# Transformer block: sparse attention and gated recurrence, mixed, then gated feed-forward

A Trainium2 kernel in Tile, and a series of changes to it. Each change is traced through the code, then its result is given.

Projections run as three matmuls on high and low parts of each operand (`mm3`), accumulate in PSUM, and leave through ScalarE and VectorE to SBUF, and some by DMA on to DRAM scratch such as `Qd`, `Kd`, `Vd` and `Id`. A recurrence over `HH` heads builds a forget gate from a tanh, takes its log, scans it, and carries 128 by 128 states. Attention runs per pair of `kv` and `qt`: `unit` computes compressed scores in `pc`, a window branch and a selected branch, each normalised by row sums kept in `sm`, and accumulates all three in the bank `pv`. The two results are mixed, projected, normalised and passed through a gated feed-forward stage that uses fewer block products. Tile pools with tags give out the slots, and dependencies tracked on each tile order the engines and DMAs.

## The inputs

The reference program's inputs, by name, type and shape:

~~~text
x: float32 [1, 1024, 1024]
positions: int32 [1, 1024]
w_in: float32 [1, 1024, 8752]
hg_lb_logits: float32 [2, 1024]
hg_norm_g: float32 [1, 128]
cmp_k_pos: float32 [1, 32, 64]
cmp_k_w1: float32 [1, 2048, 256]
cmp_k_b1: float32 [1, 256]
cmp_k_w2: float32 [1, 256, 64]
cmp_k_b2: float32 [1, 64]
cmp_v_pos: float32 [1, 32, 64]
cmp_v_w1: float32 [1, 2048, 256]
cmp_v_b1: float32 [1, 256]
cmp_v_w2: float32 [1, 256, 64]
cmp_v_b2: float32 [1, 64]
w_up_hg: float32 [1, 1024, 1024]
w_up_nsa: float32 [1, 1024, 1024]
w_o: float32 [1, 1024, 1024]
ln1_g: float32 [1, 1024]
ln1_b: float32 [1, 1024]
w_ffn_gate: float32 [1, 1024, 2816]
w_ffn_up: float32 [1, 1024, 2816]
w_ffn_down: float32 [1, 2816, 1024]
ln2_g: float32 [1, 1024]
ln2_b: float32 [1, 1024]
~~~

## The kernel

This version passes the check below. Parts that the changes do not touch are left out, as marked.

~~~python
import itertools
import math
from contextlib import ExitStack, nullcontext
import numpy as np
import concourse.bass as bass
import concourse.tile as tile
from concourse import mybir
F32 = mybir.dt.float32
F32R = mybir.dt.float32r
I32 = mybir.dt.int32
AF = mybir.ActivationFunctionType
OP = mybir.AluOpType
AX = mybir.AxisListType
S = 1024
D = 1024
KT = D // 128
ST = S // 128
KV = 4
G = 4
HD = 64
HH = 8
FF = 2816
FT = FF // 128
ALPHA = 2.0 ** 0.25
NEG = -1e30
LN_EPS = 1e-5
RMS_EPS = 1e-6
FORCE = 1000.0
EARLY = 10
TWO_PI = 2.0 * math.pi
A_ID, A_ON, A_IF, A_HF, A_N = 0, 128, 192, 193, 195
C_WB = 0
C_CB = C_WB + 128
C_CM = C_WB + 640
C_FB = C_CM + 120
C_RS = C_FB + 128
C_HM = C_RS + 256
C_N = C_HM + 128
def constant_tables():
# ... lines 40 to 44 left out
    a[:, A_IF] = np.tile((10000.0 ** (-np.arange(32) / 32)).astype(np.float32), 4)
# ... lines 46 to 62 left out
def rope_columns(width):
    c = np.arange(width).reshape(-1, 4, 2, 32)
    return c.transpose(0, 2, 1, 3).reshape(-1)
OFF = dict(zip(
# ... lines 67 to 71 left out
    def add(name, idx):
        for n, c in enumerate(np.asarray(idx).reshape(-1, 256)):
            pairs.append(c)
            names.append((name, n))
# ... lines 76 to 85 left out
PAIR_COLS, PAIRS, SINGLE_COLS = column_order()
SINGLES = {n: 8 * j for j, n in enumerate(("hq", "hf", "hg", "ga", "gb"))}
def body(tc, xT, xS, pos, csa, csb, wA, wB, wG, lbl, normg, kpos, kw1, kb1, kw2, kb2, vpos, vw1, vb1,
# ... lines 89 to 92 left out
    def copy(eng, o, i):
        if eng == "act":
            nc.scalar.copy(o, i)
        elif eng == "dve":
            nc.vector.tensor_copy(o, i)
        else:
            nc.gpsimd.tensor_copy(o, i)
    def sub(eng, o, a, b):
        e = nc.vector if eng == "dve" else nc.gpsimd
        e.tensor_tensor(o, a, b, op=OP.subtract)
    def split(hi, lo, src, e1="act", e2="dve"):
        copy(e1, hi, src)
        sub(e2, lo, src, hi.bitcast(F32))
    def dma(o, i):
        o, i = (t.bitcast(F32) if t.dtype == F32R else t for t in (o, i))
        nc.sync.dma_start(o, i)
    def dmo(o, i):
        o, i = (t.bitcast(F32) if t.dtype == F32R else t for t in (o, i))
        nc.sync.dma_start(o, i)
    def mm3(ps, ah, al, bh, bl, start, stop):
        nc.tensor.matmul(ps, ah, bh, start=start, stop=False)
        nc.tensor.matmul(ps, ah, bl, start=False, stop=False)
        nc.tensor.matmul(ps, al, bh, start=False, stop=stop)
    with ctx:
        const = ctx.enter_context(tc.tile_pool(name="const", bufs=1))
        dram = ctx.enter_context(tc.tile_pool(name="dram", bufs=1, space=bass.MemoryType.DRAM))
        ca = const.tile([128, A_N], F32, name="ca")
        ident = ca[:, A_ID:A_ID + 128]
        powc = const.tile([128, 1], F32, name="powc")
        nc.vector.memset(powc, -0.5)
        Qd = dram.tile([KV, 4, 128, S], F32, name="Qd")
        Kd = dram.tile([2, 4, 128, S], F32, name="Kd")
        Vd = dram.tile([8, 128, ST, 128], F32, name="Vd")
        Rd = dram.tile([2, 2, 128, 2, 512], F32, name="Rd")
        Id = dram.tile([HH, 128, ST, 128], F32, name="Id")
        Gd = dram.tile([2, 8, 128, S], F32, name="Gd")
        Md = dram.tile([8, 128, S], F32, name="Md")
        Ad = dram.tile([8, 128, S], F32, name="Ad")
        Bd = dram.tile([KV, G, HD, S], F32, name="Bd")
        Bf = Bd.rearrange("k g d s -> (k g d) s")
        Hd = dram.tile([ST, 128, D], F32, name="Hd")
        Td = dram.tile([FT, 128, S], F32, name="Td")
        Sd = dram.tile([EARLY, 128, 512], F32, name="Sd")
        pk = ExitStack()
        kc_ = pk.enter_context(tc.tile_pool(name="kc_", bufs=1))
        gates = kc_.tile([128, ST, 48], F32, name="gates")
        KC = kc_.tile([128, 2, KV * 64], F32R, name="KC")
        VC = kc_.tile([128, KV, 128], F32R, name="VC")
        px = ExitStack()
        xp = px.enter_context(tc.tile_pool(name="xp", bufs=1, side="right"))
        xh = xp.tile([128, KT, S], F32R, name="xh")
        xl = xp.tile([128, KT, S], F32R, name="xl")
        def chunk(pool, src, n, e1="act", e2="dve", raw=2):
            w = pool.tile([128, KT, n], F32, name="w", bufs=raw)
            dma(w, src)
            h = pool.tile([128, KT, n], F32R, name="wh")
            l = pool.tile([128, KT, n], F32R, name="wl")
            split(h, l, w, e1, e2)
            return h, l
        def proj_T(ps, w, half, c0=0):
            h, l = w
            sl = slice(half * 512, half * 512 + 512)
            cc = slice(c0, c0 + 128)
            for k in range(KT):
                mm3(ps, h[:, k, cc], l[:, k, cc], xh[:, k, sl], xl[:, k, sl], k == 0, k == KT - 1)
        def pair(name, i=0):
            return chunk(wpa, wA[PAIRS[name, i]], 256)
        def token_rows(pool, name, w, s2):
            h, l = w
            p = pool.tile([128, 2, 256], F32, name=name)
            for j in range(2):
                sl = slice((s2 + j) * 128, (s2 + j) * 128 + 128)
                for k in range(KT):
                    mm3(p[:, j], xh[:, k, sl], xl[:, k, sl], h[:, k], l[:, k], k == 0, k == KT - 1)
            return p
        p0 = ExitStack()
        pw = ExitStack()
        with p0:
            wpa = pw.enter_context(tc.tile_pool(name="wpa", bufs=2, side="right"))
            a0 = p0.enter_context(tc.tile_pool(name="a0", bufs=1))
            a2 = p0.enter_context(tc.tile_pool(name="a2", bufs=2))
            ps0 = p0.enter_context(tc.tile_pool(name="ps0", bufs=2, space=bass.MemoryType.PSUM))
            cosT = a0.tile([128, S], F32, name="cosT")
            sinT = a0.tile([128, S], F32, name="sinT")
            pt = a0.tile([128, S], I32, name="pt", tag="krt0")
            x0x = ExitStack()
            x0 = x0x.enter_context(tc.tile_pool(name="x0", bufs=1))
            src = wA[PAIRS["vc", 0]]
            w0 = [wpa.tile([128, KT, 256], d, name=n) for d, n in ((F32, "w"), (F32R, "wh"), (F32R, "wl"))]
            def piece(k, c):
                dma(w0[0][:, k, c], src[:, k, c])
                return lambda: split(w0[1][:, k, c], w0[2][:, k, c], w0[0][:, k, c])
            def rows(k, c=slice(0, S)):
                if k not in xr:
                    xr[k] = x0.tile([128, S], F32, name="xr", bufs=7)
                dma(xr[k][:, c], xT[:, k, c])
                return lambda: split(xh[:, k, c], xl[:, k, c], xr[k][:, c], "act", "dve")
# ... lines 190 to 201 left out
            ang = a0.tile([128, S], F32, name="ang", tag="krt1")
            kk = a2.tile([128, S], F32, name="kk", tag="vt", bufs=1)
# ... lines 204 to 222 left out
            def rope(name, i, sink):
                w = pair(name, i)
                for half in range(2):
                    sl = slice(half * 512, half * 512 + 512)
                    pa = ps0.tile([128, 512], F32, name="pa", bufs=2)
                    pb = ps0.tile([128, 512], F32, name="pb", bufs=2)
                    proj_T(pa, w, half)
                    proj_T(pb, w, half, 128)
                    t = [a2.tile([128, 512], F32, name=f"rt{j}") for j in range(4)]
# ... lines 232 to 238 left out
            def halves(y1, y2):
                r = [a2.tile([128, 512], F32R, name=f"rh{j}") for j in range(4)]
                split(r[0], r[2], y1)
                split(r[1], r[3], y2)
                return r
            def sink_q(kv):
                def f(half, y1, y2):
                    sl = slice(half * 512, half * 512 + 512)
                    for c, y in enumerate(halves(y1, y2)):
                        dmo(Qd[kv, c, :, sl], y)
                return f
            def sink_k(br):
                def f(half, y1, y2):
                    sl = slice(half * 512, half * 512 + 512)
                    for c, y in enumerate(halves(y1, y2)):
                        dmo(Kd[br, c, :, sl], y)
                return f
            krt = [a0.tile([128, 2, 8, 64], F32, name=f"krt{j}", tag=f"krt{j}") for j in range(2)]
            def to_blocks(dst, half, src, eng):
                o = dst[:, :, :, half * 32:half * 32 + 32].rearrange("p a r m -> p m r a")
                i = src.rearrange("p (m r a) -> p m r a", r=8, a=2)
                for a in range(2):
                    if eng == "act":
                        nc.scalar.copy(o[:, :, :, a], i[:, :, :, a])
                    else:
                        nc.gpsimd.tensor_copy(o[:, :, :, a], i[:, :, :, a])
            def sink_c(half, y1, y2):
                to_blocks(krt[0], half, y1, "act")
                to_blocks(krt[1], half, y2, "act")
            def compress_relay(kind):
                for j in range(2):
                    dmo(Rd[kind, j], krt[j].rearrange("p a r m -> p a (r m)"))
            CM = [dict(posT=kpos, w1=kw1, b1=kb1, w2=kw2, b2=kb2), dict(posT=vpos, w1=vw1, b1=vb1, w2=vw2, b2=vb2)]
            def compress_begin(kind):
                C = CM[kind]
                C["pt"] = a0.tile([128, 16], F32, name="cpos")
                nc.sync.dma_start(C["pt"], C["posT"])
                C["w2s"] = a0.tile([128, 2, 128], F32, name="w2s")
                nc.sync.dma_start(C["w2s"], C["w2"])
                C["b1s"] = a0.tile([128, 2], F32, name="b1s")
                nc.sync.dma_start(C["b1s"], C["b1"])
                C["hps"] = [ps0.tile([128, KV, 66], F32, name=f"hps{j}") for j in range(2)]
            def compress_keys(kind):
                C = CM[kind]
                kr = c0.tile([128, KV, 512], F32, name="kr")
# ... lines 284 to 292 left out
                kh = c0.tile([128, KV, 8, 68], F32R, name="kh")
                kl = c0.tile([128, KV, 8, 68], F32R, name="kl")
# ... lines 295 to 301 left out
            def compress_hidden(kind, a):
                C = CM[kind]
# ... lines 304 to 311 left out
            def compress_end(kind):
                C = CM[kind]
                w2s, b1s, hps = C["w2s"], C["b1s"], C["hps"]
                hid = a0.tile([128, 2, KV * 64], F32, name="hid")
                for j in range(2):
                    sg = a0.tile([128, KV * 64], F32, name="sg")
# ... lines 318 to 323 left out
                if kind == 0:
                    b2s = a0.tile([128, 1], F32, name="b2s")
                    for rep in range(2):
                        nc.sync.dma_start(b2s[64 * rep:64 * rep + 64], C["b2"])
                    pk = ps0.tile([128, KV * 64], F32, name="hps0")
                    for j in range(2):
                        nc.tensor.matmul(pk, w2s[:, j], hid[:, j], start=j == 0, stop=j == 1)
                    kc = a0.tile([128, KV * 64], F32, name="kcf")
                    nc.scalar.activation(kc, pk, AF.Identity, bias=b2s)
                    split(KC[:, 0], KC[:, 1], kc)
                else:
                    b2r = a0.tile([1, 64], F32, name="b2r")
                    nc.sync.dma_start(b2r, C["b2"].rearrange("d a -> a d"))
                    pv = ps0.tile([64, KV, 64], F32, name="hps0")
# ... lines 338 to 343 left out
                    vf = a0.tile([64, KV, 64], F32, name="vcf")
# ... lines 345 to 347 left out
            c0 = p0.enter_context(tc.tile_pool(name="c0", bufs=1))
            def values(name, i, evacuate):
                w = pair(name, i)
                for s2 in range(0, ST, 2):
                    evacuate(s2, token_rows(ps0, "pa" if s2 % 4 else "pb", w, s2))
            def sink_v(br):
                def f(s2, p):
                    vt = a2.tile([128, KV, 2, 128], F32R, name="vt", tag="vt", bufs=1)
                    p_ = p.rearrange("p t (c d) -> p c t d", d=64)
                    split(vt[:, :, :, :64], vt[:, :, :, 64:], p_)
                    dmo(Vd[4 * br:4 * br + 4, :, s2:s2 + 2].rearrange("c p t d -> p c (t d)"),
                        vt.rearrange("p c t d -> p c (t d)"))
                return f
            def gate_chunk():
                w = wpa.tile([128, KT, 128], F32, name="wg", tag="w")
                dma(w, wG)
                h = wpa.tile([128, KT, 128], F32R, name="wgh", tag="wh")
                l = wpa.tile([128, KT, 128], F32R, name="wgl", tag="wl")
                split(h, l, w)
                gT = a2.tile([48, S], F32, name="gT", tag="vt", bufs=1)
                for half in range(2):
                    p = ps0.tile([128, 512], F32, name="pa", bufs=2)
                    proj_T(p, (h, l), half)
                    nc.scalar.activation(gT[:, half * 512:half * 512 + 512], p[:48], AF.Tanh, scale=0.5)
                gp = ps0.tile([128, ST, 48], F32, name="pb", bufs=2)
# ... lines 373 to 375 left out
            for half in range(2):
                for j, nm in ((0, "pa"), (1, "pb")):
                    pa = ps0.tile([128, 512], F32, name=nm, bufs=2)
# ... lines 379 to 409 left out
        t1 = p1.enter_context(tc.tile_pool(name="t1", bufs=1))
        cs = t1.tile([128, C_N], F32, name="cs")
        dma(cs, csb)
        psp = p1.enter_context(tc.tile_pool(name="psp", bufs=2, space=bass.MemoryType.PSUM))
        pss = p1.enter_context(tc.tile_pool(name="pss", bufs=2, space=bass.MemoryType.PSUM))
        pst = p1.enter_context(tc.tile_pool(name="pst", bufs=2, space=bass.MemoryType.PSUM))
        psv = p1.enter_context(tc.tile_pool(name="psv", bufs=1, space=bass.MemoryType.PSUM))
        psh = p1.enter_context(tc.tile_pool(name="psh", bufs=1, space=bass.MemoryType.PSUM))
        def single(name, i):
            return chunk(H["w"], wB[SINGLES[name] + i], 128, "act", "pool", 1)
        pi = ExitStack()
        itp = pi.enter_context(tc.tile_pool(name="itp", bufs=2))
        def recurrence_values(i):
            w = pair("hi", i)
            for s2 in range(0, ST, 2):
                p = token_rows(psp, "pj", w, s2)
                it = itp.tile([128, 2, 2, 128], F32, name="it")
                copy("act", it, p.rearrange("p t (c d) -> p c t d", d=128))
                dmo(Id[2 * i:2 * i + 2, :, s2:s2 + 2].rearrange("c p t d -> p c (t d)"),
                    it.rearrange("p c t d -> p c (t d)"))
                yield
        p1h = ExitStack()
        H = {}
        def begin_recurrence():
            h1 = H["h1"] = p1h.enter_context(tc.tile_pool(name="h1", bufs=1))
            H["w"] = px.enter_context(tc.tile_pool(name="wpb", bufs=2, side="right"))
            lb = h1.tile([128, HH], F32, name="lb")
            lb1 = h1.tile([128, HH], F32, name="lb1")
            lbm = h1.tile([128, HH], F32, name="lbm")
            lg = h1.tile([128, 2, HH], F32, name="lg")
            lt = h1.tile([128, 2, HH], F32, name="lt")
            ng = h1.tile([128, 1], F32, name="ng")
            nc.sync.dma_start(lg, lbl)
            nc.sync.dma_start(ng, normg)
            nc.vector.tensor_tensor(lt[:, 0], lg[:, 0], lg[:, 1], op=OP.max)
            for j in range(2):
                nc.vector.tensor_tensor(lg[:, j], lg[:, j], lt[:, 0], op=OP.subtract)
            nc.scalar.activation(lg, lg, AF.Exp)
            nc.vector.tensor_tensor(lt[:, 0], lg[:, 0], lg[:, 1], op=OP.add)
            nc.vector.reciprocal(lt[:, 1], lt[:, 0])
            nc.vector.tensor_tensor(lb, lg[:, 0], lt[:, 1], op=OP.mult)
            nc.vector.tensor_scalar(lb1, lb, -0.5, 0.5, op0=OP.mult, op1=OP.add)
            nc.vector.tensor_tensor(lbm, lb, lb1, op=OP.add)
            nc.vector.tensor_scalar(ng, ng, 0.5, None, op0=OP.mult)
            hmi = cs[:, C_HM:C_HM + 128].bitcast(I32)
            at = h1.tile([128, 4, 128], F32, name="at")
            nc.vector.memset(at, 0.0)
            H.update(lb1=lb1, lbm=lbm, ng=ng, hmi=hmi, at=at)
        def forget(h, T):
            h1 = H["h1"]
            W = single("hf", h)
            for half in range(2):
                p = psp.tile([128, 512], F32, name="pj")
                proj_T(p, W, half)
                f = T["f", half] = h1.tile([128, 512], F32, name="f", bufs=4)
                nc.scalar.activation(f, p, AF.Tanh, scale=0.5)
                yield
            i = None
            for half in (1, 0):
                f = T["f", half]
                with (tc.issue_after(i.ins) if i is not None else nullcontext()):
                    i = nc.vector.tensor_scalar(f, f, H["lb1"][:, h:h + 1], H["lbm"][:, h:h + 1],
                                                op0=OP.mult, op1=OP.add)
            with tc.high_priority(offset=400):
                for half in range(2):
                    b = T["b", half] = h1.tile([128, 512], F32, name="b", bufs=2)
                    nc.scalar.activation(b, T["f", half], AF.Ln)
            for half in range(2):
                f, b = T["f", half], T["b", half]
                nc.vector.tensor_scalar(f, f, -1.0, 1.0, op0=OP.mult, op1=OP.add)
                for j in range(2):
                    bj = b[:, 256 * j:256 * j + 256]
                    nc.vector.tensor_tensor_scan(bj, cs[:, C_RS:C_RS + 256], bj, 0.0, op0=OP.mult, op1=OP.add)
        def query(h, T):
            h1 = H["h1"]
            W = single("hq", h)
            for half in range(2):
                eb = T["eb", half] = h1.tile([128, 512], F32, name="eb", bufs=2)
                nc.scalar.activation(eb, T["b", half], AF.Exp)
                p = psp.tile([128, 512], F32, name="pj")
                proj_T(p, W, half)
                qd = T["qd", half] = h1.tile([128, 512], F32, name="qd", bufs=2)
                nc.vector.tensor_tensor(qd, p, eb, op=OP.mult)
                yield
        def output_gate(h, T):
            h1 = H["h1"]
            W = single("hg", h)
            for half in range(2):
                p = psp.tile([128, 512], F32, name="pj")
                proj_T(p, W, half)
                sg = h1.tile([128, 512], F32, name="sg")
                T["g", half] = h1.tile([128, 512], F32, name="g", bufs=2)
                nc.scalar.activation(sg, p, AF.Tanh, scale=0.5)
                nc.vector.scalar_tensor_tensor(T["g", half], sg, 1.0, p, op0=OP.add, op1=OP.mult)
                yield
        def states(h, half, T):
            h1, hmi, at = H["h1"], H["hmi"], H["at"]
            f, b, eb, qd, vi = T["f", half], T["b", half], T["eb", half], T["qd", half], T["vi"]
            ki = h1.tile([128, 512], F32, name="ki", bufs=1)
            nc.scalar.activation(ki, b, AF.Exp, scale=-1.0)
            b3 = b.rearrange("p (c t) -> p c t", t=64)
            ke = h1.tile([128, 512], F32, name="ke")
            nc.gpsimd.tensor_tensor(ke.rearrange("p (c t) -> p c t", t=64),
                                    b3[:, :, 63:64].to_broadcast([128, 8, 64]), b3, op=OP.subtract)
            nc.scalar.activation(ke, ke, AF.Exp)
            nc.gpsimd.tensor_tensor(ke, ke, f, op=OP.mult)
            nc.gpsimd.tensor_tensor(ki, ki, f, op=OP.mult)
            S_ = T["S", half] = [T["st"]]
            for p0_ in (0, 2):
                hps = psh.tile([128, 512], F32, name="hps")
# ... lines 520 to 525 left out
                kt_ = h1.tile([128, 2, 256], F32, name="kt", bufs=1)
# ... lines 527 to 530 left out
                hb = psh.tile([128, 512], F32, name="hb", tag="hps")
# ... lines 532 to 535 left out
                for q in range(4):
                    t0 = p0_ * 128 + q * 64
                    sn = h1.tile([128, 128], F32, name="st", bufs=9)
# ... lines 539 to 542 left out
        def outputs(h, half, T):
            h1, at = H["h1"], H["at"]
            qd, vi, S_ = T["qd", half], T["vi"], T["S", half]
            o = T["o", half] = h1.tile([128, 512], F32, name="o", tag="f", bufs=4)
            pot = psh.tile([128, 512], F32, name="pot", tag="hps")
# ... lines 548 to 556 left out
            o2 = h1.tile([128, 512], F32, name="o2", tag="ki", bufs=1)
            nc.scalar.activation(o2, pot, AF.Square)
            hr = psh.tile([128, 512], F32, name="hps")
# ... lines 560 to 565 left out
        def finish(h, T):
            for half in range(2):
                p = psp.tile([128, 512], F32, name="pj")
# ... lines 569 to 576 left out
        def begin_states(h, T):
            h1 = H["h1"]
            vi = T["vi"] = h1.tile([128, ST, 128], F32, name="vi")
            dma(vi, Id[h])
            T["st"] = h1.tile([128, 128], F32, name="st", bufs=9)
            nc.vector.memset(T["st"], 0.0)
            T["rs"] = h1.tile([128, 8], F32, name="rs", bufs=2)
        def recurrences():
            Ts = [{} for _ in range(HH)]
            later = {}
            def at(n, fn, *a):
                later.setdefault(n, []).append((fn, a))
            for h in range(HH):
# ... lines 590 to 597 left out
            for h in range(HH):
                T = Ts[h]
# ... lines 600 to 610 left out
        def mixing_gate(which, i):
            w = single("ga" if which == 0 else "gb", i)
            for half in range(2):
                p = psp.tile([128, 512], F32, name="pj")
                proj_T(p, w, half)
                sg = H["h1"].tile([128, 512], F32, name="sgo", tag="sg")
                nc.scalar.activation(sg, p, AF.Tanh, scale=0.5)
                dmo(Gd[which, i, :, half * 512:half * 512 + 512], sg)
                yield
        def load_kv(kv):
            r = {}
            for br in range(2):
                t = t1.tile([128, 2, S + 64 * br], F32R, name=f"K{br}")
# ... lines 624 to 628 left out
                t = t1.tile([128, ST, 128], F32R, name=f"V{br}")
# ... lines 630 to 632 left out
        def unit(kv, qt, KV_):
            Q = t1.tile([128, G, 128], F32R, name="Q", bufs=2)
# ... lines 635 to 640 left out
            pc = t1.tile([128, G, 64], F32, name="pc", bufs=2)
            sm = t1.tile([128, 8, G], F32, name="sm", bufs=2)
            bb = None
            def branch(br):
# ... lines 645 to 648 left out
                nx = nk + 64 * br
                npc = 1 if nx <= 512 else 2
                wx = nx // npc
                mb = None
                if br == 0 and bb is not None:
                    mb = t1.tile([128, 512], F32, name="mb")
                    b0 = (nk - wx) // 64
                    nc.gpsimd.tensor_tensor(
                        mb[:, :wx].rearrange("p (b s) -> p b s", s=64),
                        cs[:, C_CB + 512 - wx:C_CB + 512].rearrange("p (b s) -> p b s", s=64),
                        bb[:, b0:b0 + wx // 64, None].to_broadcast([128, wx // 64, 64]), op=OP.add)
                mx = t1.tile([128, G, 2], F32, name="mx", bufs=2)
                Pt = t1.tile([128, G, S if br == 0 else 640], F32, name=f"P{br}")
                den, c = sm[:, 2 + 2 * br], sm[:, 3 + 2 * br]
                for g in range(G):
                    P = Pt[:, g]
                    for pi in range(npc):
                        ps = pss.tile([128, 512], F32, name="sc")
                        ks = slice(k0 + pi * wx, k0 + pi * wx + wx)
                        for c_ in range(2):
                            nc.tensor.matmul(ps[:, :wx], Q[:, g], KV_["k", br][:, c_, ks],
                                             start=c_ == 0, stop=c_ == 1)
                        w = wx
                        if br == 1 and pi == npc - 1:
                            w -= 64
                            nc.vector.tensor_tensor(pc[:, g], ps[:, w:wx],
                                                    cs[:, C_CM + 56 - 8 * qt:C_CM + 120 - 8 * qt], op=OP.add)
                        po = P[:, pi * wx:pi * wx + w]
                        pi_ = ps[:, :w]
                        if br == 1 and qt >= 4:
                            m = cs[:, C_WB + pi * wx:C_WB + pi * wx + w]
                        elif br == 1 or bb is None:
                            m = cs[:, C_CB + 512 - nk + pi * wx:C_CB + 512 - nk + pi * wx + w]
                        elif pi == npc - 1:
                            m = mb[:, :w]
                        else:
                            m = bb[:, :w // 64, None].to_broadcast([128, w // 64, 64])
                            po = po.rearrange("p (b s) -> p b s", s=64)
                            pi_ = pi_.rearrange("p (b s) -> p b s", s=64)
                        nc.vector.tensor_tensor_reduce(po, pi_, m, -0.125, mx[:, g, 0:1] if pi else -3.0 * NEG,
                                                       op0=OP.add, op1=OP.min, accum_out=mx[:, g, pi:pi + 1])
                    nc.scalar.activation(P[:, :nk], P[:, :nk], AF.Exp, scale=-1.0, bias=mx[:, g, npc - 1:npc],
                                         accum_out=den[:, g:g + 1])
                    cg = c[:, g:g + 1]
                    nc.vector.tensor_scalar(cg, den[:, g:g + 1], 1e-30, None, op0=OP.max)
                    nc.vector.reciprocal(cg, cg)
                    nc.vector.tensor_tensor(cg, cg, gt(1 + br)[:, g:g + 1], op=OP.mult)
                    if g == G - 1:
                        nc.scalar.activation(P[:, :nk], P[:, :nk], AF.Copy, scale=cg)
                    else:
                        nc.gpsimd.tensor_tensor(P[:, :nk], P[:, :nk], cg.to_broadcast([128, nk]), op=OP.mult)
                return Pt, k0 // 128, nk // 128
            def turned(src, n):
                pt = pst.tile([128, 512], F32, name="pt")
                for g in range(G):
                    nc.tensor.transpose(pt[:n, g * 128:g * 128 + 128], src[:, g], ident)
                return pt[:n]
            pv = psv.tile([128, 512], F32, name="pv")
            Pw, kw0, nw = branch(1)
            nc.vector.tensor_reduce(sm[:, 0], pc, op=OP.max, axis=AX.X)
            nc.vector.tensor_tensor(pc, pc, sm[:, 0, :, None].to_broadcast([128, G, 64]), op=OP.subtract)
            nc.scalar.activation(pc, pc, AF.Exp, scale=0.125)
            if qt == 0:
                nc.vector.scalar_tensor_tensor(pc, cs[:, None, C_CM + 56:C_CM + 120].to_broadcast([128, G, 64]),
                                               -1.0, pc, op0=OP.is_ge, op1=OP.mult)
            nc.vector.tensor_reduce(sm[:, 1], pc, op=OP.add, axis=AX.X)
            nc.vector.tensor_scalar(sm[:, 1], sm[:, 1], 1e-30, None, op0=OP.max)
            nc.vector.reciprocal(sm[:, 1], sm[:, 1])
            nc.vector.tensor_tensor(pc, pc, sm[:, 1, :, None].to_broadcast([128, G, 64]), op=OP.mult)
            if qt >= 4:
                im = t1.tile([128, 4, 16], F32, name="im", bufs=1)
                pg = t1.tile([128, 64], F32, name="pg", bufs=1)
                nc.vector.tensor_reduce(pg, pc.rearrange("p g n -> p n g"), op=OP.add, axis=AX.X)
                p4 = pg.rearrange("p (k j) -> p k j", j=4)
                nc.vector.tensor_reduce(im[:, 0], p4[:, :, :3], op=OP.add, axis=AX.X)
                nc.vector.scalar_tensor_tensor(im[:, 0], p4[:, :, 3], 0.5, im[:, 0], op0=OP.mult, op1=OP.add)
                nc.vector.scalar_tensor_tensor(im[:, 0, 1:], p4[:, :15, 3], 0.5, im[:, 0, 1:],
                                               op0=OP.mult, op1=OP.add)
                nc.vector.tensor_tensor(im[:, 0], im[:, 0], cs[:, C_FB + qt * 16:C_FB + qt * 16 + 16],
                                        op=OP.add)
                t8 = t1.tile([128, 10], F32, name="t8", bufs=2)
                nc.vector.max(t8[:, :8], im[:, 0])
                thr, cnt = t8[:, 7:8], t8[:, 8:9]
                nc.vector.tensor_scalar(im[:, 1], im[:, 0], thr, None, op0=OP.is_gt)
# ... lines 733 to 738 left out
                bb = t1.tile([128, 16], F32, name="bb", bufs=2)
                nc.vector.tensor_scalar(bb, im[:, 1], -NEG, NEG, op0=OP.mult, op1=OP.add)
            nc.gpsimd.tensor_tensor(pc, pc, gt(0)[:, :, None].to_broadcast([128, G, 64]), op=OP.mult)
            Psl, _, ns = branch(0)
            tiles = [(Pw[:, :, j * 128:j * 128 + 128], KV_["v", 1][:, kw0 + j]) for j in range(nw)]
            tiles += [(Psl[:, :, j * 128:j * 128 + 128], KV_["v", 0][:, j]) for j in range(ns)]
            for i, (src, v) in enumerate(tiles):
                ph = t1.tile([128, 512], F32R, name="ph", bufs=2)
                pl = t1.tile([128, 512], F32R, name="pl", bufs=2)
# ... lines 748 to 750 left out
                if i == nw - 1:
                    pt = turned(pc, 64)
                    ph = t1.tile([128, 512], F32R, name="ph", bufs=2)
                    split(ph[:64], ph[64:], pt)
                    nc.tensor.matmul(pv, VC[:, kv], ph, start=False, stop=False)
            ob = t1.tile([64, 512], F32, name="ob")
# ... lines 757 to 760 left out
        def filler():
# ... lines 762 to 772 left out
            for m in range(KT):
                up_a(m)
                yield 10.4
        def tiles_of(qt):
            return qt + 1 + min(qt + 1, 5)
        U = {}
        pu = ExitStack()
        def begin_up():
            U["wq"] = pu.enter_context(tc.tile_pool(name="wq", bufs=2, side="right"))
            U["sg"] = pu.enter_context(tc.tile_pool(name="sg_", bufs=2, side="right"))
            U["ab"] = [pu.enter_context(tc.tile_pool(name=f"ab{n}", bufs=n, side="right")) for n in (5, 3)]
            U["a"] = [load_split(k, Ad[k], ('pool', 'dve')[k % 2]) for k in range(KT)]
        def load_split(k, src, e):
            r = U["sg"].tile([128, S], F32, name="abr")
            dma(r, src)
            t = U["ab"][k // 5].tile([128, 2, S], F32R, name="ab")
            split(t[:, 0], t[:, 1], r, "act", e)
            return t[:, 0], t[:, 1]
        def up(pool, name, w, A, half):
            p = pool.tile([128, 512], F32, name=name)
            sl = slice(half * 512, half * 512 + 512)
            for k, (h, l) in enumerate(A):
                mm3(p, w[0][:, k], w[1][:, k], h[:, sl], l[:, sl], k == 0, k == len(A) - 1)
            return p
        def up_a(m):
            w = chunk(U["wq"], wuh[m], 128, "act", "pool")
            for half in range(2):
                sl = slice(half * 512, half * 512 + 512)
                gt_ = U["sg"].tile([128, 512], F32, name="gt")
                dma(gt_, Gd[0, m, :, sl])
                p = up(psp, "pj", w, U["a"], half)
                t = U["sg"].tile([128, 512], F32, name="mg")
# ... lines 805 to 808 left out
        KV_ = None
# ... lines 810 to 812 left out
        for kv, qt in units:
            if qt == ST - 1:
                KV_ = load_kv(kv)
# ... lines 816 to 833 left out
        mt = p2.enter_context(tc.tile_pool(name="mt", bufs=1))
        p3 = ExitStack()
        mtb = p3.enter_context(tc.tile_pool(name="mtb", bufs=1))
        w3 = p3.enter_context(tc.tile_pool(name="w3", bufs=1))
        psx = ExitStack()
        ps3 = psx.enter_context(tc.tile_pool(name="ps3", bufs=2, space=bass.MemoryType.PSUM))
        ps2x = ExitStack()
        ps2 = ps2x.enter_context(tc.tile_pool(name="ps2", bufs=4, space=bass.MemoryType.PSUM))
        mh = [[p.tile([128, KT, 512], F32R, name=n) for n in ("mA", "mB")] for p in (mt, mtb)]
        U["b"] = [load_split(k, Bf[k * 128:k * 128 + 128], "dve") for k in range(KT)]
        for m in range(KT):
            w = chunk(U["wq"], wun[m], 128)
            for half in range(2):
                sl = slice(half * 512, half * 512 + 512)
                gt_ = U["sg"].tile([128, 512], F32, name="gt")
                dma(gt_, Gd[1, m, :, sl])
                m1 = U["sg"].tile([128, 512], F32, name="m1", bufs=1)
                dma(m1, Md[m, :, sl])
                p = up(ps2, "p2", w, U["b"], half)
                t = U["sg"].tile([128, 512], F32, name="mg")
# ... lines 854 to 859 left out
        hx = p2.enter_context(tc.tile_pool(name="hx", bufs=1, side="right"))
        ac1 = p2.enter_context(tc.tile_pool(name="ac1", bufs=1, side="right"))
        accp = p3.enter_context(tc.tile_pool(name="accp", bufs=1, side="right"))
        acc = accp.tile([128, ST, D], F32, name="acc")
        n3 = p3.enter_context(tc.tile_pool(name="n3", bufs=2, side="right"))
        ps2x.close()
        psg = pz.enter_context(tc.tile_pool(name="psg", bufs=2, space=bass.MemoryType.PSUM, side="right"))
        B11 = hx.tile([128, 2, 4, 512], F32R, name="B11")
        B21 = hx.tile([128, 2, 4, 512], F32R, name="B21")
        def norm(y, gb, pool, store=None):
            halves = [slice(0, 512), slice(512, D)]
            st6 = pool.tile([128, 2, 6], F32, name="st6")
            for j, cc in enumerate(halves):
                nc.vector.bn_stats(st6[:, j], y[:, cc])
            mv = pool.tile([128, 2], F32, name="mv")
            nc.vector.bn_aggr(mv, st6)
            rs = pool.tile([128, 1], F32, name="rs")
            nc.vector.tensor_scalar(rs, mv[:, 1:2], LN_EPS, None, op0=OP.add)
            nc.gpsimd.tensor_tensor(rs, rs, powc, op=OP.pow)
            if store is None:
                mb = pool.tile([128, 1], F32, name="mb")
# ... lines 881 to 891 left out
        def out_projection(st, c, cc, W):
            half, j = st // 4, st % 4
            xr = n3.tile([128, 512], F32, name="xr", bufs=3)
            dma(xr, xS[st, :, cc])
            p = ps3.tile([128, 512], F32, name="p3")
            for k in range(KT):
                a = [t[:, k, j * 128:j * 128 + 128] for t in mh[half]]
                mm3(p, a[0], a[1], W[k][:, 0], W[k][:, 1], k == 0, k == KT - 1)
            nc.vector.scalar_tensor_tensor(acc[:, st, cc], xr, ALPHA, p, op0=OP.mult, op1=OP.add)
        late = {}
        def first_norm(st):
            half, j = st // 4, st % 4
            if st == 4:
                late["raw"] = mt.tile([128, KT, 512], F32, name="raw1", tag="mA")
                late["B22"] = mt.tile([128, 2, 4, 512], F32R, name="B22", tag="mB")
# ... lines 907 to 909 left out
            for c in range(2):
                p = ps3.tile([128, 512], F32, name="pt3")
# ... lines 912 to 924 left out
        g1 = n3.tile([128, 2 * D], F32, name="g1", bufs=1)
        dma(g1, ln1.to_broadcast([128, 2 * D]))
        def out_weights(c):
            W = []
            for k in range(KT):
                r = w3.tile([128, 512], F32, name="wor", bufs=2)
                dma(r, wo[c, :, k])
                w = w3.tile([128, 2, 512], F32R, name="wo", bufs=8)
                split(w[:, 0], w[:, 1], r)
                W.append(w)
            return W
        for half, c in ((0, 0), (0, 1), (1, 1), (1, 0)):
            if (half, c) != (1, 1):
                W = out_weights(c)
# ... lines 939 to 944 left out
        tx = p2.enter_context(tc.tile_pool(name="tx", bufs=1))
        ac2 = p2.enter_context(tc.tile_pool(name="ac2", bufs=1, side="right"))
        psd = pz.enter_context(tc.tile_pool(name="psd", bufs=2, space=bass.MemoryType.PSUM))
        T1, T2, T3, T4 = [tx.tile([128, 2, 4, 512], F32R, name=f"T{n}") for n in range(1, 5)]
        raw1, B22 = late["raw"], late["B22"]
        def activation_sums(kp):
            ks = slice(2 * kp, 2 * kp + 2)
            b12, b22 = raw1[:, ks], raw1[:, 4 + 2 * kp:6 + 2 * kp]
            t = [ac2.tile([128, 2, 512], F32, name="ac", bufs=6) for _ in range(4)]
# ... lines 954 to 965 left out
        def put(W, n, x, pool, bufs, e):
            t = W[n] = pool.tile([128, 2, 4, 128], F32R, name="ac", bufs=bufs)
            split(t[:, 0], t[:, 1], x, "act", e)
        def weights_first(src, f, i):
            r = (ac1, ac2)[i % 2].tile([128, KT, 256], F32, name="wf")
            dma(r[:, :, :128], src[f][:, :, :128])
            W = {}
            put(W, "A11", r[:, :4, :128], ac1, 4, "dve")
            put(W, "A12", r[:, 4:, :128], ac1, 4, "dve")
            return W
        def weight_sums(src, f, i, early):
            r = (ac1, ac2)[i % 2].tile([128, KT, 256], F32, name="wf")
            dma(r, src[f])
            a11, a12, a21, a22 = r[:, :4, :128], r[:, 4:, :128], r[:, :4, 128:], r[:, 4:, 128:]
            W = {}
            def total(a, b, op):
                t = ac2.tile([128, 4, 128], F32, name="su", bufs=3)
                nc.gpsimd.tensor_tensor(t, a, b, op=op)
                return t
# ... lines 985 to 998 left out
        def product(ps, A, B, begins):
            for k in range(4):
                for n, (a, b) in enumerate(((0, 0), (0, 1), (1, 0))):
                    nc.tensor.matmul(ps, A[:, a, k], B[:, b, k], start=begins and k == 0 and n == 0,
                                     stop=k == 3 and n == 2, skip_group_check=not begins)
        class Unit:
            def __init__(self, W, sink, s1=None):
                self.W, self.sink, self.s1 = W, sink, s1
            def first(self):
                W = self.W
                self.a = psg.tile([128, 512], F32, name="pa")
                product(self.a, W["A11"], B11, True)
                self.s1 = ac2.tile([128, 512], F32, name="s1", bufs=2)
                nc.scalar.copy(self.s1, self.a)
            def second(self):
                product(self.a, self.W["A12"], B21, False)
                self.sink(0, 0, self.a, None)
            def sixth(self):
                b = psg.tile([128, 512], F32, name="pb")
                product(b, self.W["S2"], T2, True)
                self.u2 = ac2.tile([128, 512], F32, name="u2", bufs=2)
                nc.vector.tensor_tensor(self.u2, b, self.s1, op=OP.add)
            def seventh(self):
                self.c = psd.tile([128, 512], F32, name="pc")
                product(self.c, self.W["S3"], T3, True)
                self.u3 = ac2.tile([128, 512], F32, name="u3")
                nc.vector.tensor_tensor(self.u3, self.c, self.u2, op=OP.add)
            def fifth(self):
                self.d = psd.tile([128, 512], F32, name="pd")
                product(self.d, self.W["S1"], T1, True)
                self.sink(1, 1, self.d, self.u3)
            def fourth(self):
                product(self.c, self.W["A22"], T4, False)
                self.sink(1, 0, self.c, self.u2)
            def third(self):
                product(self.d, self.W["S4"], B22, False)
                self.sink(0, 1, self.d, self.u2)
            def rest(self):
                self.sixth()
                self.seventh()
                self.fifth()
        G_ = {}
        def kept_gate(f, m, half):
            return G_["early"] if "tg" not in G_ else G_["tg"][:, 4 * (f % 2) + 2 * m + half]
        def gate_sink(f):
            def sink(m, half, ps, u):
                if "tg" not in G_:
                    G_["early"] = ac2.tile([128, 512], F32, name="u2", bufs=2)
# ... lines 1047 to 1050 left out
                th = ac2.tile([128, 512], F32, name="th", bufs=2)
# ... lines 1052 to 1054 left out
        def up_sink(f):
            def sink(m, half, ps, u):
                t = kept_gate(f, m, half)
                if u is not None:
                    th = ac2.tile([128, 512], F32, name="th", bufs=2)
                    nc.vector.tensor_tensor(th, ps, u, op=OP.add)
                    nc.gpsimd.tensor_tensor(t, t, th, op=OP.mult)
                else:
                    nc.vector.tensor_tensor(t, t, ps, op=OP.mult)
                dmo(Td[2 * f + m, :, half * 512:half * 512 + 512], t)
# ... lines 1065 to 1074 left out
        G_["tg"] = mt.tile([128, 8, 512], F32, name="tg", tag="mA")
        ahead = {}
        for i in range(FT):
            early = i < EARLY
            W = weight_sums(*source(i), early)
            u = Unit(W, sink_of(i))
            if early:
                u.s1 = ac2.tile([128, 512], F32, name="s1", bufs=2)
# ... lines 1083 to 1086 left out
            if i == FT - 1:
                r = (ac1, ac2)[FT % 2].tile([128, 2, D], F32, name="wf")
                dma(r, wfd[0:2].rearrange("f p d -> p f d"))
                for f in range(2):
                    t = ac2.tile([128, 512], F32, name="su", bufs=3)
                    dma(t, Td[f, :, :512])
                    a = ac1.tile([128, 2, 512], F32R, name="ac", bufs=4)
# ... lines 1094 to 1096 left out
                    w = [ac2.tile([128, 2, 512], F32R, name="ac", bufs=6) for _ in range(2)]
# ... lines 1098 to 1106 left out
        def down(ps, kept, st, f):
            act, wd = kept[f]
            ss = slice(st * 128, st * 128 + 128)
            for c in range(2):
                mm3(ps[st][c], act[:, 0, ss], act[:, 1, ss], wd[c][:, 0], wd[c][:, 1], f == 0, f == FT - 1)
        def down_banks():
            return [[(psg, psd)[st // 2].tile([128, 512], F32, name=("pa", "pb", "pc", "pd")[2 * (st // 2) + c])
                     for c in range(2)] for st in range(4)]
# ... lines 1115 to 1119 left out
        a5 = pz.enter_context(tc.tile_pool(name="a5", bufs=2, side="right"))
        n4 = pz.enter_context(tc.tile_pool(name="n4", bufs=2))
        LAST = 5
        g2 = n4.tile([128, 2 * D], F32, name="g2", bufs=1)
        for half in range(2):
            sl = slice(half * 512, half * 512 + 512)
            ps = down_banks() if half else banks
            y = [n4.tile([128, D], F32, name="y", bufs=4) for _ in range(4)]
            kept = {}
            for f in range(0 if half else 2, FT):
                r = a5.tile([128, D], F32, name="wr", bufs=3)
                dma(r, wfd[f])
                wd = a5.tile([128, 2, D], F32R, name="wd", bufs=LAST + 2)
                split(wd[:, 0], wd[:, 1], r)
                t = a5.tile([128, 512], F32, name="tr", bufs=3)
                dma(t, Td[f, :, sl])
                act = a5.tile([128, 2, 512], F32R, name="act", bufs=LAST + 2)
# ... lines 1137 to 1160 left out
    def tiles(m, n):
        r, c = m.shape
        return f(m.reshape(r // 128, 128, c // n, n).transpose(2, 1, 0, 3))
    def pos_t(p):
        return f(p.reshape(2, 8, 2, 64).transpose(2, 3, 0, 1).reshape(128, 16))
# ... lines 1166 to 1192 left out
NAMES = ["xT", "xS", "pos", "csa", "csb", "wA", "wB", "wG", "lbl", "normg", "kpos", "kw1", "kb1", "kw2",
         "kb2", "vpos", "vw1", "vb1", "vw2", "vb2", "wuh", "wun", "wo", "ln1", "wfg", "wfu", "wfd", "ln2"]
def kernel(**inputs):
# ... lines 1196 to 1200 left out
    for n in NAMES:
        arrays[f"in_{n}_dram"] = arr[n]
        args.append(nc.dram_tensor(f"in_{n}_dram", arr[n].shape, mybir.dt.from_np(arr[n].dtype),
                                   kind="ExternalInput").ap())
    args.append(nc.dram_tensor("out_0_dram", (1, S, D), F32, kind="ExternalOutput").ap())
# ... lines 1206 to 1210 left out
~~~

## The check

Each version is built for the chip and then run in the instruction-level simulator with its race detector on. The run must end, and the outputs must be finite and agree with the reference within bounds. A version can fail by a data race (a PSUM bank conflict among them), a semaphore race, a deadlock, NaN or inf, wrong values, a read of memory that it has not written, or a refusal by the build. The simulator fills memory that was never written with NaN and refuses most reads of bytes that still belong to an earlier tile. Tile gives a tile its slot at its first write; tiles of one tag take their slots in the order in which the code first writes them, while other ready work may be reordered; a deadlock over slots is found when the kernel is built.

## Change 1, to the kernel above

~~~diff
--- before.py
+++ after.py
@@ -712,9 +712,11 @@
                 nc.vector.scalar_tensor_tensor(pc, cs[:, None, C_CM + 56:C_CM + 120].to_broadcast([128, G, 64]),
                                                -1.0, pc, op0=OP.is_ge, op1=OP.mult)
             nc.vector.tensor_reduce(sm[:, 1], pc, op=OP.add, axis=AX.X)
-            nc.vector.tensor_scalar(sm[:, 1], sm[:, 1], 1e-30, None, op0=OP.max)
+            if qt == 0:
+                nc.vector.tensor_scalar(sm[:, 1], sm[:, 1], 1e-30, None, op0=OP.max)
             nc.vector.reciprocal(sm[:, 1], sm[:, 1])
-            nc.vector.tensor_tensor(pc, pc, sm[:, 1, :, None].to_broadcast([128, G, 64]), op=OP.mult)
+            nc.vector.scalar_tensor_tensor(pc, sm[:, 1, :, None].to_broadcast([128, G, 64]), 1e30, pc,
+                                           op0=OP.min, op1=OP.mult)
             if qt >= 4:
                 im = t1.tile([128, 4, 16], F32, name="im", bufs=1)
                 pg = t1.tile([128, 64], F32, name="pg", bufs=1)
~~~

The change applies the 1e-30 floor on `sm[:, 1]` only for `qt == 0`, and normalises `pc` with one `scalar_tensor_tensor` that caps the reciprocal at 1e30 and multiplies. Two things are to be checked: whether every row sum in `sm[:, 1]` is above zero when `qt > 0`, and whether the in-place `scalar_tensor_tensor` gives the same `pc` as the old multiply for fully masked rows at `qt == 0`.

`nc.vector.tensor_reduce(sm[:, 0], pc, op=OP.max, axis=AX.X)` takes each row's maximum over 64 columns, and the next line subtracts it. The largest entry of every row and head becomes 0, and `AF.Exp` makes it 1, even in a row whose entries all stand at -1e30. The one line that zeroes entries afterwards sits under `if qt == 0:`. For `qt > 0` every sum is therefore between 1 and 64, its reciprocal is at most 1, and neither the floor nor the cap would change it.

At `qt == 0` a fully masked row holds 64 zeros, so its sum is 0. The kept floor raises it to 1e-30 before `reciprocal`, which gives about 1e30, far below the fp32 limit of 3.4e38. The `scalar_tensor_tensor` computes (sum reciprocal min 1e30) times `pc`, and 1e30 times 0 is 0, as with the old multiply. Other rows keep their maximum of 1, so the cap is idle. Output and second input are the same elements of `pc`, each read for its own result, so working in place changes nothing.

Verdict: it passes the check.

Result: the version passed the check.

## Change 2, to the kernel above

~~~diff
--- before.py
+++ after.py
@@ -450,11 +450,15 @@
             nc.vector.tensor_tensor(lb, lg[:, 0], lt[:, 1], op=OP.mult)
             nc.vector.tensor_scalar(lb1, lb, -0.5, 0.5, op0=OP.mult, op1=OP.add)
             nc.vector.tensor_tensor(lbm, lb, lb1, op=OP.add)
+            lb2 = h1.tile([128, HH], F32, name="lb2")
+            lbn = h1.tile([128, HH], F32, name="lbn")
+            nc.vector.tensor_scalar(lb2, lbm, -1.0, 1.0, op0=OP.mult, op1=OP.add)
+            nc.vector.tensor_scalar(lbn, lb1, -1.0, None, op0=OP.mult)
             nc.vector.tensor_scalar(ng, ng, 0.5, None, op0=OP.mult)
             hmi = cs[:, C_HM:C_HM + 128].bitcast(I32)
             at = h1.tile([128, 4, 128], F32, name="at")
             nc.vector.memset(at, 0.0)
-            H.update(lb1=lb1, lbm=lbm, ng=ng, hmi=hmi, at=at)
+            H.update(lb1=lb1, lbm=lbm, lb2=lb2, lbn=lbn, ng=ng, hmi=hmi, at=at)
         def forget(h, T):
             h1 = H["h1"]
             W = single("hf", h)
@@ -464,19 +468,14 @@
                 f = T["f", half] = h1.tile([128, 512], F32, name="f", bufs=4)
                 nc.scalar.activation(f, p, AF.Tanh, scale=0.5)
                 yield
-            i = None
-            for half in (1, 0):
-                f = T["f", half]
-                with (tc.issue_after(i.ins) if i is not None else nullcontext()):
-                    i = nc.vector.tensor_scalar(f, f, H["lb1"][:, h:h + 1], H["lbm"][:, h:h + 1],
-                                                op0=OP.mult, op1=OP.add)
             with tc.high_priority(offset=400):
                 for half in range(2):
                     b = T["b", half] = h1.tile([128, 512], F32, name="b", bufs=2)
-                    nc.scalar.activation(b, T["f", half], AF.Ln)
+                    nc.scalar.activation(b, T["f", half], AF.Ln, scale=H["lb1"][:, h:h + 1],
+                                         bias=H["lbm"][:, h:h + 1])
             for half in range(2):
                 f, b = T["f", half], T["b", half]
-                nc.vector.tensor_scalar(f, f, -1.0, 1.0, op0=OP.mult, op1=OP.add)
+                nc.scalar.activation(f, f, AF.Identity, scale=H["lbn"][:, h:h + 1], bias=H["lb2"][:, h:h + 1])
                 for j in range(2):
                     bj = b[:, 256 * j:256 * j + 256]
                     nc.vector.tensor_tensor_scan(bj, cs[:, C_RS:C_RS + 256], bj, 0.0, op0=OP.mult, op1=OP.add)
@@ -689,14 +688,18 @@
                                                        op0=OP.add, op1=OP.min, accum_out=mx[:, g, pi:pi + 1])
                     nc.scalar.activation(P[:, :nk], P[:, :nk], AF.Exp, scale=-1.0, bias=mx[:, g, npc - 1:npc],
                                          accum_out=den[:, g:g + 1])
-                    cg = c[:, g:g + 1]
-                    nc.vector.tensor_scalar(cg, den[:, g:g + 1], 1e-30, None, op0=OP.max)
-                    nc.vector.reciprocal(cg, cg)
-                    nc.vector.tensor_tensor(cg, cg, gt(1 + br)[:, g:g + 1], op=OP.mult)
-                    if g == G - 1:
-                        nc.scalar.activation(P[:, :nk], P[:, :nk], AF.Copy, scale=cg)
-                    else:
-                        nc.gpsimd.tensor_tensor(P[:, :nk], P[:, :nk], cg.to_broadcast([128, nk]), op=OP.mult)
+                    if g % 2 == 0:
+                        continue
+                    c2 = c[:, g - 1:g + 1]
+                    nc.vector.reciprocal(c2, den[:, g - 1:g + 1])
+                    nc.vector.scalar_tensor_tensor(c2, c2, 1e30, gt(1 + br)[:, g - 1:g + 1],
+                                                   op0=OP.min, op1=OP.mult)
+                    for i in (g - 1, g):
+                        P, cg = Pt[:, i, :nk], c[:, i:i + 1]
+                        if i == G - 1:
+                            nc.scalar.activation(P, P, AF.Copy, scale=cg)
+                        else:
+                            nc.gpsimd.tensor_tensor(P, P, cg.to_broadcast([128, nk]), op=OP.mult)
                 return Pt, k0 // 128, nk // 128
             def turned(src, n):
                 pt = pst.tile([128, 512], F32, name="pt")
~~~

The change moves the `lb1`/`lbm` affine into `AF.Ln`, forms the complement with `AF.Identity`, and normalises `branch` heads in pairs with a 1e30 cap. Two things are to be checked: whether `lbn` and `lb2` applied to the tanh in `f` give one minus the gate whose log is in `b`, and whether both columns of `den` are written and nonzero before each paired reciprocal.

`begin_recurrence` sets `lb1` to (1 - lb)/2 and `lbm` to `lb + lb1`; the new lines set `lbn` to `-lb1` and `lb2` to `1 - lbm`. `f` now keeps the bare tanh t. The Trainium skill's page "ScalarE: Activation LUTs" gives an activation as func(scale * in + bias), with per-partition operands allowed. `AF.Ln` thus takes the log of `lb1 * t + lbm`, and `AF.Identity` writes `1 - lbm - lb1 * t`, which is one minus that gate up to rounding. The second overwrites `f`, which the first reads, so the tracked dependency keeps the log ahead.

In `branch`, each head g writes `den[:, g:g+1]` through `accum_out` of its `AF.Exp`. The `continue` skips even g, so the reciprocals run at g = 1 on columns 0 and 1 and at g = 3 on columns 2 and 3, all written by then. `P` holds -0.125 times the masked score, and `mx` is its minimum: masked entries reach 2.5e29 at most, below the start value 3e30. The minimum entry gives exp(0) = 1, so every `den` is at least 1. The loop over `(g - 1, g)` then scales both rows of `Pt` once.

Verdict: it passes the check.

Result: the version passed the check.

## Change 3, on top of change 1

~~~diff
--- before.py
+++ after.py
@@ -712,8 +712,6 @@
                 nc.vector.scalar_tensor_tensor(pc, cs[:, None, C_CM + 56:C_CM + 120].to_broadcast([128, G, 64]),
                                                -1.0, pc, op0=OP.is_ge, op1=OP.mult)
             nc.vector.tensor_reduce(sm[:, 1], pc, op=OP.add, axis=AX.X)
-            if qt == 0:
-                nc.vector.tensor_scalar(sm[:, 1], sm[:, 1], 1e-30, None, op0=OP.max)
             nc.vector.reciprocal(sm[:, 1], sm[:, 1])
             nc.vector.scalar_tensor_tensor(pc, sm[:, 1, :, None].to_broadcast([128, G, 64]), 1e30, pc,
                                            op0=OP.min, op1=OP.mult)
~~~

The change removes the remaining 1e-30 floor on `sm[:, 1]` at `qt == 0`, leaving the 1e30 cap after the reciprocal. Two things are to be checked: whether every zero sum in `sm[:, 1]` is a positive zero whose reciprocal `OP.min` turns into 1e30, and whether `pc` is exactly zero throughout the rows with such a sum.

`C_CM` windows move 8 columns per 128 query rows, one column per 16 tokens, and `pos_t` lays out 32 positions per compressed key. Rows 0 to 30 of the first tile precede the end of the first key and are fully masked. There all entries equal -1e30, the subtract leaves 0, `AF.Exp` gives 1, and the `OP.is_ge` line multiplies by 0. The sum of 64 positive zeros is a positive zero, its reciprocal is +inf, and `OP.min` would map that to 1e30.

The same multiply leaves `pc` exactly 0 throughout those rows, so the product after the cap would be 0.

What decides lies between the two. `nc.vector.reciprocal(sm[:, 1], sm[:, 1])` stores inf in `sm[:, 1]`, and the next instruction reads it, broadcast to `[128, G, 64]`. The cap is an operation inside that reader, so inf is already its operand. The check fails a version on inf, and it is met here in `sm`. In fp32 arithmetic the cap and the zeros would still yield zero rows, so only the check's rule is broken.

Verdict: it produces NaN or inf.

Result: the version produced NaN or inf.

~~~text
NonfiniteError: sm_4831 has 7936 nonfinite elements, 24.21875%
~~~

## Change 4, on top of change 2

~~~diff
--- before.py
+++ after.py
@@ -471,11 +471,10 @@
             with tc.high_priority(offset=400):
                 for half in range(2):
                     b = T["b", half] = h1.tile([128, 512], F32, name="b", bufs=2)
-                    nc.scalar.activation(b, T["f", half], AF.Ln, scale=H["lb1"][:, h:h + 1],
-                                         bias=H["lbm"][:, h:h + 1])
+                    nc.scalar.activation(b, T["f", half], AF.Ln)
             for half in range(2):
                 f, b = T["f", half], T["b", half]
-                nc.scalar.activation(f, f, AF.Identity, scale=H["lbn"][:, h:h + 1], bias=H["lb2"][:, h:h + 1])
+                nc.vector.tensor_scalar(f, f, -1.0, 1.0, op0=OP.mult, op1=OP.add)
                 for j in range(2):
                     bj = b[:, 256 * j:256 * j + 256]
                     nc.vector.tensor_tensor_scan(bj, cs[:, C_RS:C_RS + 256], bj, 0.0, op0=OP.mult, op1=OP.add)
@@ -715,9 +714,11 @@
                 nc.vector.scalar_tensor_tensor(pc, cs[:, None, C_CM + 56:C_CM + 120].to_broadcast([128, G, 64]),
                                                -1.0, pc, op0=OP.is_ge, op1=OP.mult)
             nc.vector.tensor_reduce(sm[:, 1], pc, op=OP.add, axis=AX.X)
-            nc.vector.tensor_scalar(sm[:, 1], sm[:, 1], 1e-30, None, op0=OP.max)
+            if qt == 0:
+                nc.vector.tensor_scalar(sm[:, 1], sm[:, 1], 1e-30, None, op0=OP.max)
             nc.vector.reciprocal(sm[:, 1], sm[:, 1])
-            nc.vector.tensor_tensor(pc, pc, sm[:, 1, :, None].to_broadcast([128, G, 64]), op=OP.mult)
+            nc.vector.scalar_tensor_tensor(pc, sm[:, 1, :, None].to_broadcast([128, G, 64]), 1e30, pc,
+                                           op0=OP.min, op1=OP.mult)
             if qt >= 4:
                 im = t1.tile([128, 4, 16], F32, name="im", bufs=1)
                 pg = t1.tile([128, 64], F32, name="pg", bufs=1)
~~~

The change drops scale and bias from `AF.Ln`, replaces the `AF.Identity` complement with a `tensor_scalar` by -1.0 and 1.0, and normalises `pc` with a capped reciprocal, flooring `sm[:, 1]` only at `qt == 0`. Two things are to be checked: whether `sm[:, 1]` is nonzero for `qt > 0`, and whether `T["f", half]` holds the gate `lb1 * tanh + lbm` when `AF.Ln` reads it.

Each row of `pc` has its maximum `sm[:, 0]` subtracted before `AF.Exp`, so at least one of its 64 entries is exp(0) = 1. The masking multiply runs only under `if qt == 0:`, where the floor stays. For `qt > 0` the sum lies between 1 and 64 and is never zero; this place holds.

In `forget`, `nc.scalar.activation(f, p, AF.Tanh, scale=0.5)` fills `f`. In the version it starts from, `lb1` and `lbm` reach the log only as `scale` and `bias` of `AF.Ln`, while `f` stays a bare tanh. The diff strikes those operands, and the body still goes from the `yield` straight to the log. `AF.Ln` therefore reads tanh(p/2) from `f`. `proj_T` adds no bias, so `p` takes both signs; every negative `p` gives a negative tanh, whose log is NaN.

A second fault follows: the `tensor_scalar` forms 1 - tanh where one minus the gate is due. It overwrites `f` only after the log has read it, and its finite values could show only in the outputs, so the NaN is met first.

Verdict: it produces NaN or inf.

Result: the version produced NaN or inf.

~~~text
NonfiniteError: dt.float32@f_4687_set:[[512, 128], [1, 512]]_acted has 32527 nan elements, 49.63226318359375%
~~~

## Change 5, on top of change 2

~~~diff
--- before.py
+++ after.py
@@ -715,9 +715,11 @@
                 nc.vector.scalar_tensor_tensor(pc, cs[:, None, C_CM + 56:C_CM + 120].to_broadcast([128, G, 64]),
                                                -1.0, pc, op0=OP.is_ge, op1=OP.mult)
             nc.vector.tensor_reduce(sm[:, 1], pc, op=OP.add, axis=AX.X)
-            nc.vector.tensor_scalar(sm[:, 1], sm[:, 1], 1e-30, None, op0=OP.max)
+            if qt == 0:
+                nc.vector.tensor_scalar(sm[:, 1], sm[:, 1], 1e-30, None, op0=OP.max)
             nc.vector.reciprocal(sm[:, 1], sm[:, 1])
-            nc.vector.tensor_tensor(pc, pc, sm[:, 1, :, None].to_broadcast([128, G, 64]), op=OP.mult)
+            nc.vector.scalar_tensor_tensor(pc, sm[:, 1, :, None].to_broadcast([128, G, 64]), 1e30, pc,
+                                           op0=OP.min, op1=OP.mult)
             if qt >= 4:
                 im = t1.tile([128, 4, 16], F32, name="im", bufs=1)
                 pg = t1.tile([128, 64], F32, name="pg", bufs=1)
~~~

The change limits the 1e-30 floor on `sm[:, 1]` to `qt == 0` and folds a 1e30 cap on the reciprocal into the multiply that normalises `pc`. Two things are to be checked: whether the fused instruction keeps fully masked rows of `pc` finite and zero at `qt == 0`, and whether each unit with `qt > 0` has a nonzero sum in every row of `sm[:, 1]`.

At `qt == 0` the `OP.is_ge` line multiplies masked entries of `pc` by 0, so a fully masked row sums to 0. The floor still stands there ahead of `reciprocal`: 0 becomes 1e-30, and the reciprocal is about 1e30, finite in fp32. The fused instruction takes the minimum of that and 1e30, then multiplies by `pc`; 1e30 times 0 is 0. Both its inputs and its output hold finite numbers, and each element of `pc` is read only for the result that replaces it. Masked rows stay finite and zero.

For `qt > 0` that masking line is not emitted. Between the scores and the sum stand the row maximum in `sm[:, 0]`, the subtract, and `AF.Exp` with `scale=0.125`. The entry equal to the maximum becomes exp(0) = 1, and all others lie in [0, 1]. The sum over 64 columns is therefore within 1 to 64 for each of the 128 rows and `G` heads. The old floor at 1e-30 never acted on such a sum, and the reciprocal, at most 1, passes the cap unchanged.

Verdict: it passes the check.

Result: the version passed the check.

## Change 6, on top of change 5

~~~diff
--- before.py
+++ after.py
@@ -468,6 +468,12 @@
                 f = T["f", half] = h1.tile([128, 512], F32, name="f", bufs=4)
                 nc.scalar.activation(f, p, AF.Tanh, scale=0.5)
                 yield
+            i = None
+            for half in (1, 0):
+                f = T["f", half]
+                with (tc.issue_after(i.ins) if i is not None else nullcontext()):
+                    i = nc.vector.tensor_scalar(f, f, H["lb1"][:, h:h + 1], H["lbm"][:, h:h + 1],
+                                                op0=OP.mult, op1=OP.add)
             with tc.high_priority(offset=400):
                 for half in range(2):
                     b = T["b", half] = h1.tile([128, 512], F32, name="b", bufs=2)
~~~

The change adds to `forget` an in-place `tensor_scalar` on `f` by `lb1` and `lbm`, half 1 first, between the Tanh activations and `AF.Ln`. Two things are to be checked: whether the `tc.issue_after` edge between the halves agrees with the order their slots and readers need, and whether the `lb1`/`lbm` affine reaches the inputs of the log and of the complement exactly once.

Both `f` tiles are already written by their Tanh activations when the added loop starts, and `tensor_scalar` works in place, so it takes no slot. The `tc.issue_after` edge puts half 0 behind half 1 on VectorE. `AF.Ln` of each half waits for its own `tensor_scalar`, and neither of these waits for a log. No circle forms, and this place holds.

After the loop `f` holds the gate g = `lb1 * t + lbm`, with t the tanh. `AF.Ln` still carries `scale=H["lb1"][:, h:h + 1]` and `bias=H["lbm"][:, h:h + 1]`, so it takes the log of `lb1 * g + lbm`. `AF.Identity` still applies `lbn` and `lb2`, giving `1 - lbm - lb1 * g`, which is `lb1 * (1 - g)` because `1 - lbm` equals `lb1`. The affine is applied twice.

With lb = 0.5, `lb1` is 0.25 and `lbm` 0.75. At t = 0 the gate should be 0.75 with log -0.288; the log taken is of 0.9375, -0.065. The complement is 0.0625 for 0.25. All stays finite, but the scan in `b` and the keys in `states` use wrong decays and weights, so the outputs disagree.

Verdict: it gives wrong values.

Result: the version gave wrong values.

~~~text
output 0 (1, 1024, 1024): relative error 8.019e-01 (under 2e-2 is asked for); farthest at (0, 631, 273): 55.73982620239258 for -241.9898223876953
~~~

## Change 7, to the kernel above

~~~diff
--- before.py
+++ after.py
@@ -464,12 +464,6 @@
                 f = T["f", half] = h1.tile([128, 512], F32, name="f", bufs=4)
                 nc.scalar.activation(f, p, AF.Tanh, scale=0.5)
                 yield
-            i = None
-            for half in (1, 0):
-                f = T["f", half]
-                with (tc.issue_after(i.ins) if i is not None else nullcontext()):
-                    i = nc.vector.tensor_scalar(f, f, H["lb1"][:, h:h + 1], H["lbm"][:, h:h + 1],
-                                                op0=OP.mult, op1=OP.add)
             with tc.high_priority(offset=400):
                 for half in range(2):
                     b = T["b", half] = h1.tile([128, 512], F32, name="b", bufs=2)
~~~

The change removes from `forget` the in-place `tensor_scalar` that scales `f` by `lb1` and adds `lbm`, along with its `tc.issue_after` ordering. Two things are to be checked: whether every value of `T["f", half]` that `AF.Ln` reads is the positive forget gate, and whether the `f` handed to `states` is one minus the gate whose log is in `b`.

`nc.scalar.activation(f, p, AF.Tanh, scale=0.5)` leaves values between -1 and 1 in `f`. The deleted `tensor_scalar` was the step that turned them into `lb1 * t + lbm`, which with `lb1` = (1 - lb)/2 and `lbm` = (1 + lb)/2 runs from lb to 1 and is always positive. Now the `yield` is followed directly by `nc.scalar.activation(b, T["f", half], AF.Ln)`, which has neither scale nor bias. It reads tanh(p/2). `proj_T` only multiplies inputs by weights and adds no bias, so `p` takes both signs over the 128 by 512 entries of a half. Every negative entry asks for the log of a negative number, which is NaN. The first place breaks at the read of `f`.

The later `tensor_scalar` with -1.0 and 1.0 writes 1 - t into `f`, up to 2, where one minus the gate is `lb1 * (1 - t)`. This is a second fault, but its values are finite. It overwrites `f`, so it waits until the log has read the tile, and the NaN is met first.

Verdict: it produces NaN or inf.

Result: the version produced NaN or inf.

~~~text
NonfiniteError: dt.float32@f_4802_set:[[512, 128], [1, 512]]_acted has 32527 nan elements, 49.63226318359375%
~~~
